# A change to a kernel

A Trainium2 kernel in Tile. Each change is traced through the code before it is run; then its result is given, and at the end why.

## The inputs

From the reference program:

~~~python
D_MODEL = 1024
BATCH = 1
SEQ = 256
DEPTH = 1
HEAD_DIM = 64
Q_BLOCK = 128
A_HEADS = 4
IDX_HEADS = 4
IDX_DIM = 32
DSA_TOPK = 256
B_HEADS = 4
N_NSA_KV = 6
CMP_BLOCK = 32
CMP_STRIDE = 16
CMP_HIDDEN = 256
SLC_BLOCK = 64
SLC_TOPN = 16
WINDOW = 512
FORCE_SCORE = 1e9
C_HEADS = 4
C_VDIM = 2 * HEAD_DIM
N_BUCKETS = 32
MAX_DISTANCE = 128
N_BIAS_HEADS = A_HEADS + B_HEADS + C_HEADS
N_EXPERTS = 32
TOP_K = 4
D_FF = D_MODEL
SWIGLU_LIMIT = 7.0
SWIGLU_ALPHA = 1.702
DN_ALPHA = (2 * DEPTH) ** 0.25
DN_BETA = (8 * DEPTH) ** -0.25
LN_EPS = 1e-5
A_W = A_HEADS * HEAD_DIM
B_W = B_HEADS * HEAD_DIM
C_W = C_HEADS * C_VDIM
IN_SIZES = (A_HEADS * HEAD_DIM, HEAD_DIM, HEAD_DIM,
            IDX_HEADS * IDX_DIM, IDX_DIM, IDX_HEADS,
            B_HEADS * HEAD_DIM, N_NSA_KV * HEAD_DIM, 3 * B_HEADS,
            C_HEADS * 2 * HEAD_DIM, C_HEADS * 2 * HEAD_DIM, C_W,
            3 * D_MODEL)
D_IN = sum(IN_SIZES)
kernel_name = "hybrid_dsa_nsa_diff_moe_deepnorm_adaln"
def setup_inputs(seed: int = 0) -> dict:
    key = jax.random.key(seed)
    ks = jax.random.split(key, 32)
    L, D = DEPTH, D_MODEL
    cmp_in = CMP_BLOCK * HEAD_DIM
    return {
        "x": _normal(ks[0], (BATCH, SEQ, D), 1.0),
        "c": _normal(ks[1], (BATCH, D), 1.0),
        "rel_bias": _normal(ks[2], (N_BUCKETS, N_BIAS_HEADS), 0.5),
        "mod_attn_w": _normal(ks[3], (L, D, 3 * D), 0.1 * D ** -0.5),
        "mod_attn_b": _normal(ks[4], (L, 3 * D), 0.02),
        "w_in": _normal(ks[5], (L, D, D_IN), D ** -0.5),
        "cmp_pos": _normal(ks[6], (L, 2, CMP_BLOCK, HEAD_DIM), 0.1),
        "cmp_w1": _normal(ks[7], (L, 2, cmp_in, CMP_HIDDEN), cmp_in ** -0.5),
        "cmp_w2": _normal(ks[8], (L, 2, CMP_HIDDEN, HEAD_DIM), CMP_HIDDEN ** -0.5),
        "diff_lambda": _normal(ks[9], (L, 4, HEAD_DIM), 0.1),
        "diff_norm_g": 1.0 + _normal(ks[10], (L, C_VDIM), 0.02),
        "w_branch_a": _normal(ks[11], (L, A_W, D), A_W ** -0.5),
        "w_branch_b": _normal(ks[12], (L, B_W, D), B_W ** -0.5),
        "w_branch_c": _normal(ks[13], (L, C_W, D), C_W ** -0.5),
        "w_out": _normal(ks[14], (L, D, D), DN_BETA * D ** -0.5),
        "ln1_g": 1.0 + _normal(ks[15], (L, D), 0.02),
        "ln1_b": _normal(ks[16], (L, D), 0.02),
        "mod_ffn_w": _normal(ks[17], (L, D, 3 * D), 0.1 * D ** -0.5),
        "mod_ffn_b": _normal(ks[18], (L, 3 * D), 0.02),
        "router_w": _normal(ks[19], (L, D, N_EXPERTS), D ** -0.5),
        "router_b": _normal(ks[20], (L, N_EXPERTS), 0.01),
        "exp_w_gu": _normal(ks[21], (L, N_EXPERTS, D, 2 * D_FF), D ** -0.5),
        "exp_b_gu": _normal(ks[22], (L, N_EXPERTS, 2 * D_FF), 0.02),
        "exp_w_down": _normal(ks[23], (L, N_EXPERTS, D_FF, D), DN_BETA * D_FF ** -0.5),
        "exp_b_down": _normal(ks[24], (L, N_EXPERTS, D), 0.02),
        "ln2_g": 1.0 + _normal(ks[25], (L, D), 0.02),
        "ln2_b": _normal(ks[26], (L, D), 0.02),
    }
def setup_inputs(seed=0):
    import zlib
    import numpy as np
    out = dict(_drawn_inputs(seed))
    spreads = {}
    factors = {'cmp_pos': 3.288,
     'diff_lambda': 5.356,
     'diff_norm_g': 6.158,
     'router_b': 4.155,
     'exp_b_gu': 8.0,
     'exp_b_down': 6.38,
     'ln2_g': 2.801,
     'ln2_b': 2.803}
    for name, (base, spread) in spreads.items():
        noise = np.random.default_rng([zlib.crc32(name.encode()), seed]).standard_normal(out[name].shape)
        drawn = base * np.exp(spread * noise) if base else spread * noise
        out[name] = __import__('jax').numpy.asarray(drawn.astype(out[name].dtype))
    for name, factor in factors.items():
        out[name] = (out[name] * factor).astype(out[name].dtype)
    return out
~~~

## The kernel

This version passes the check below. Parts that the changes do not touch are left out, as marked.

~~~python
import math
from contextlib import ExitStack
import numpy as np
import concourse.bass as bass
import concourse.tile as tile
from concourse import mybir
F32 = mybir.dt.float32
F32R = mybir.dt.float32r
I32 = mybir.dt.int32
AF = mybir.ActivationFunctionType
OP = mybir.AluOpType
AX = mybir.AxisListType
S = 256
D = 1024
NE = 32
LAM_INIT = 0.2
ALPHA = 2.0 ** 0.25
# ... lines 18 to 23 left out
RAW_BUFS = 5
AHEAD = 4
CONSTS = {}
def _constants():
# ... lines 28 to 46 left out
    at, arrays = 0, []
    for name, a in parts:
# ... lines 49 to 51 left out
        arrays.append(a)
# ... lines 53 to 64 left out
class Stream:
    def __init__(self, nc, pool, ahead):
        self.nc, self.pool, self.ahead = nc, pool, ahead
        self.todo, self.highs, self.lows, self.parts, self.at = [], 0, 0, {}, {}
        self.extra = None
    def raw(self, ap, n=2048):
        r = self.pool.tile([128, 2048], F32, tag="raw", name="raw", bufs=RAW_BUFS)
        self.nc.sync.dma_start(out=r[:, :n], in_=ap)
        return r
    def tile(self, tag, half=None):
        if self.extra is not None and half % 7 < 3:
            return self.extra.tile([128, 1024], F32R, tag=tag + "2", name=tag, bufs=3)
        return self.pool.tile([128, 1024], F32R, tag=tag, name=tag, bufs=4)
    def add(self, key, get, n=2048):
        self.at[key] = len(self.todo)
        self.todo.append((key, get, n))
    def high(self, last):
        while self.highs <= min(last, 2 * len(self.todo) - 1):
# ... lines 83 to 85 left out
            if s == 0:
                self.cur = self.raw(get(), n)
# ... lines 88 to 93 left out
    def low(self, last):
        while self.lows <= min(last, self.highs - 1):
            part = self.parts[self.lows]
            src, hi, _, m = part
# ... lines 98 to 104 left out
    def use(self, key, s):
# ... lines 106 to 108 left out
        _, hi, lo, m = self.parts.pop(h)
        return lambda a, w: (hi[:, a:a + w], lo[:, a:a + w])
def body(tc, A, taps=None):
    nc = tc.nc
    ctx = ExitStack()
    V, ACT, PE, POOL = nc.vector, nc.scalar, nc.tensor, nc.gpsimd
    with ctx:
        wp = ctx.enter_context(tc.tile_pool(name="w", bufs=1))
        cp = ctx.enter_context(tc.tile_pool(name="const", bufs=1))
        psp = ctx.enter_context(tc.tile_pool(name="ps", bufs=8, space=bass.MemoryType.PSUM))
        dp = ctx.enter_context(tc.tile_pool(name="dram", bufs=1, space=bass.MemoryType.DRAM))
        ctx.enter_context(tc.manual_schedule(engines={mybir.EngineType.PE, mybir.EngineType.SP, mybir.EngineType.Pool}))
        W = Stream(nc, wp, 3)
# ... lines 122 to 133 left out
        cst = cp.tile([128, A["cst"].shape[1]], F32, name="cst")
        def C(name, rows=128):
            at, n = CONSTS[name]
            return cst[:rows, at:at + n]
        eps = cp.tile([128, 1], F32, name="eps")
        V.memset(eps, EPS)
# ... lines 140 to 142 left out
        def s8(shape, name, dt=F32):
            return cp.tile(shape, dt, tag="s8", name=name, bufs=6)
        g2d = dp.tile([1, D], F32, name="g2d")
        p1 = ExitStack()
        with p1:
            q = p1.enter_context(tc.tile_pool(name="p1", bufs=1))
            def s4(name, shape=(128, D)):
                return q.tile(list(shape), F32, tag="s4", name=name, bufs=8)
            def s2(name, shape=(128, 512), dt=F32):
                return q.tile(list(shape), dt, tag="s2", name=name, bufs=11)
            def s1(name, shape):
                return q.tile(list(shape), F32, tag="s1", name=name, bufs=7)
            def s15(name, shape=(128, 384)):
                return q.tile(list(shape), F32, tag="s15", name=name, bufs=9)
# ... lines 157 to 159 left out
            POOL.dma_start(out=mb, in_=A["moda_b"])
            crow = s4("crow")
            nc.sync.dma_start(out=crow, in_=A["crow"].partition_broadcast(128))
            xT = s8([128, 8, S], "xT")
            moda = {0: W.raw(A["moda"][0])}
            nc.sync.dma_start(out=xT[:, 0:2], in_=A["xT"][:, 0:2])
            wg1 = {0: W.raw(A["wg1"][0], 1504)}
            srow = s4("srow")
            ACT.activation(srow, crow, AF.Tanh, scale=0.5)
# ... lines 169 to 177 left out
            POOL.memset(tab, 1.0)
            def small_loads():
                nc.sync.dma_start(out=ccol, in_=A["ccol"])
                nc.sync.dma_start(out=cst, in_=A["cst"])
                nc.sync.dma_start(out=tab[0:32], in_=A["rel"])
                nc.sync.dma_start(out=onehot, in_=A["onehot"])
                nc.sync.dma_start(out=pos, in_=A["cpos"])
                for dup in range(2):
                    nc.sync.dma_start(out=w2[:, :, :, dup], in_=A["cw2"])
                nc.sync.dma_start(out=dl, in_=A["dlam"].partition_broadcast(128))
                nc.sync.dma_start(out=gC, in_=A["dnorm"].partition_broadcast(128))
                nc.sync.dma_start(out=rw, in_=A["rw"])
                nc.sync.dma_start(out=rb, in_=A["rb"].partition_broadcast(128))
# ... lines 191 to 193 left out
            hh = s8([128, 8, S], "hh", F32R)
            hl = s8([128, 8, S], "hl", F32R)
            g1 = [ps() for _ in range(7)]
            g1w = {}
            def g1_prepare(k):
                r = moda.pop(k) if k in moda else W.raw(A["moda"][k])
                w = wg1.pop(k) if k in wg1 else W.raw(A["wg1"][k], 1504)
                if k in (2, 4, 6):
                    nc.sync.dma_start(out=xT[:, k:k + 2], in_=A["xT"][:, k:k + 2])
# ... lines 203 to 205 left out
                for s in (1, 0):
                    V.tensor_tensor_reduce(out=junk, in0=r[:, s * D:(s + 1) * D], in1=srow, scale=0.5,
# ... lines 208 to 211 left out
                ACT.activation(ht, xT[:, k], AF.Identity, scale=sc1[:, k:k + 1], bias=mod[:, k:k + 1])
                ACT.activation(hh[:, k], ht, AF.Copy)
                V.tensor_sub(hl[:, k], ht, hh[:, k].bitcast(F32))
                for half, pieces in enumerate((
# ... lines 216 to 220 left out
                )):
                    hi, lo = W.tile("hi"), W.tile("lo")
# ... lines 223 to 231 left out
            def g1_multiply(k):
                for half in range(2):
                    hi, lo = g1w.pop((k, half))
                    for n in range(7):
                        blk = 7 * half + n
                        o = g1[blk // 2][:, (blk % 2) * 256:(blk % 2) * 256 + 256]
                        c = slice(n * 128, (n + 1) * 128)
# ... lines 239 to 244 left out
            ACT.activation(scol, ccol, AF.Tanh, scale=0.5)
            V.scalar_tensor_tensor(scol, scol, 1.0, ccol, op0=OP.add, op1=OP.mult)
            V.tensor_scalar(scol, scol, 0.5, None, op0=OP.mult)
            W.add("u0", lambda: A["wu0"], 1664)
            for u in range(4):
                W.add(("c", u), lambda u=u: A["wck"][u] if u < 2 else A["wcv"][u - 2])
                W.add(("cmp", u), lambda u=u: A["cw1"][u // 2, u % 2])
            for u in range(12):
                W.add(("mg", u), lambda u=u: A["wmg"][u])
            for name, u in (("br", 0), ("br", 1), ("out", 0), ("br", 2), ("out", 1), ("br", 3), ("out", 2), ("out", 3)):
                W.add((name, u), lambda name=name, u=u: A["w" + name][u])
            W.ensure(2)
            qT = s8([128, 8, S], "qT")
# ... lines 258 to 265 left out
            ACT.activation(qT[:, 0], g1[0][:, 256:512], AF.Copy, scale=0.125)
# ... lines 267 to 272 left out
            POOL.dma_start(out=kv[64:128, 0, 0:255], in_=kvt[0:64, 0, 0:255])
            POOL.dma_start(out=kv[0:64, 1], in_=kvt[64:128, 1])
            ACT.activation(qT[:, 1:3], bank(1), AF.Copy, scale=0.125)
            V.tensor_copy(kT[:, 1:3], bank(6))
            ACT.activation(qT[:, 3:5], bank(2), AF.Copy, scale=0.125)
            ACT.activation(qT[:, 5:7], bank(3), AF.Copy, scale=0.125)
            vpad = s4("vpad", (128, 2, 448))
            POOL.memset(vpad, 0.0)
# ... lines 281 to 283 left out
            for s in range(2):
                w = W.use("u0", s)
                for i in range(2):
                    t = slice(i * 128, (i + 1) * 128)
# ... lines 288 to 296 left out
            POOL.dma_start(out=bd, in_=brow)
            POOL.dma_start(out=skew, in_=bd[:, None, :].to_broadcast([12, 128, 384]))
            src = skew[:]
            def bias_tile(f):
                t = s4("bias", (128, 4, 256))
                POOL.dma_start(out=t, in_=bass.AP(tensor=src.tensor, offset=src.offset + 127 + f * 4 * 128 * 384,
                                                  ap=[[383, 128], [128 * 384, 4], [1, 256]]))
                return t
            for i in range(2):
# ... lines 306 to 308 left out
                ACT.activation(bg[:, i], bb[i][:, 196:208].rearrange("p (h c) -> p h c", h=4), AF.Tanh, scale=0.5)
# ... lines 310 to 312 left out
            for h in range(4):
                b = ps()
                rows = slice(32 * h, 32 * h + 32)
                mm(b[:, 0:128], ix[rows, 0, 0:128], ix[rows, 1, 0:128], True, True, tile_position=(32 * h, 0))
                mm(b[:, 128:384], ix[rows, 0, 128:256], ix[rows, 1, :], True, True, tile_position=(32 * h, 0))
                t = s15("isc")
                ACT.activation(t, b[:, 0:384], AF.Relu, scale=32 ** -0.5)
                isc.append(t)
# ... lines 321 to 330 left out
            def take(rounds):
                for _ in range(rounds):
                    for i, wk in enumerate((work[:, 0:128], work[:, 128:384])):
                        V.max(out=m8[i], in_=wk)
                    for i, wk in enumerate((work[:, 0:128], work[:, 128:384])):
                        V.match_replace(out=wk, in_to_replace=m8[i], in_values=wk, imm_value=TAKEN)
            blks = []
            for j in range(2):
# ... lines 339 to 345 left out
                blks.append(bs)
            hb = ps()
            def compress(u):
                j, kh = divmod(u, 2)
                for s in range(2):
                    w = W.use(("cmp", u), s)
                    for k4 in range(4):
                        x = blks[j][:, 8 * kh + 4 * s + k4].rearrange("p r n -> p (r n)")
                        for n, part in enumerate(w(k4 * 256, 256)):
# ... lines 355 to 359 left out
            for u in range(2):
                for s in range(2):
                    w = W.use(("c", u), s)
# ... lines 363 to 373 left out
            for u in range(2):
                for s in range(2):
                    w = W.use(("c", 2 + u), s)
                    if u == 0:
                        ACT.activation(ckT[:, 2 * s:2 * s + 2], bk[s].rearrange("p (a t) -> p a t", a=2), AF.Copy)
                    for i in range(2):
                        t = slice(i * 128, (i + 1) * 128)
# ... lines 381 to 398 left out
            POOL.memset(hidv, 0.0)
            vc = s1("vc", (128, 2, 128))
            POOL.memset(vc, 0.0)
            Pc = s1("Pc", (128, 2, 4, 32))
            POOL.memset(Pc, 0.0)
# ... lines 404 to 408 left out
            def compressed_1():
# ... lines 410 to 413 left out
                ACT.activation(gt, gt, AF.Tanh, scale=math.sqrt(2.0 / math.pi))
# ... lines 415 to 430 left out
            def compressed_4():
                for e in range(2):
                    b = ps()
                    rows = slice(64 * e, 64 * e + 64)
                    for i in range(2):
                        for pr in range(2):
                            mm(b[:, i * 32 + pr * 16:i * 32 + pr * 16 + 15], qT[rows, 2 + pr, i * 128:(i + 1) * 128],
                               kc[rows, 0:15], True, True, tile_position=(64 * e, 0))
# ... lines 439 to 444 left out
                V.tensor_tensor(P3, P3, cm.rearrange("p i h -> p (i h)")[:, :, None].to_broadcast([128, 8, 15]),
                                OP.subtract)
                ACT.activation(P3, P3, AF.Exp)
            def compressed_5():
                V.tensor_reduce(cs, Pc[:, :, :, 0:15], axis=AX.X, op=OP.add)
                V.tensor_scalar(cs, cs, 1e-30, None, op0=OP.max)
                V.reciprocal(cs, cs)
# ... lines 452 to 459 left out
            tgx = s8([128, 4, 512], "tgx")
            gbank = {}
            def gate_half(u, s):
                w = W.use(("mg", u), s)
# ... lines 464 to 471 left out
            def gate_out(u):
                t = tgx[:, u] if u < 4 else s2("tg")
                ACT.activation(t, gbank.pop(u), AF.Tanh, scale=0.5)
                tg[u // 3, u % 3] = t
            R = {}
            def mod_row(r0, bias_row, done):
                state = {}
                def half(n):
                    if n == 0:
                        state["a"] = s4("acc")
                        POOL.memset(state["a"], 0.0)
                        POOL.dma_start(out=state["a"][0:1, :], in_=A["rows"][bias_row:bias_row + 1])
                    if n % 2 == 0:
                        state["r"] = W.raw(A["modg"][r0 + n // 2])
                    V.scalar_tensor_tensor(state["a"], state["r"][:, (n % 2) * D:(n % 2 + 1) * D], scol[:, n:n + 1],
                                           state["a"], op0=OP.mult, op1=OP.add)
                def total():
                    for n in range(2):
                        b = ps()
                        mm(b, C("ones"), state["a"][:, n * 512:(n + 1) * 512], True, True)
                        done(b, slice(n * 512, (n + 1) * 512))
                return [lambda n=n: half(n) for n in range(8)] + [total]
            def row(i):
                t = s4("row")
                POOL.dma_start(out=t, in_=A["rows"][i].partition_broadcast(128))
# ... lines 497 to 508 left out
            def gate2_done(b, c):
                if c.start == 0:
                    R["g2"] = s4("g2")
                V.tensor_scalar(R["g2"][:, c], b, 1.0, None, op0=OP.add)
                if c.start:
                    nc.sync.dma_start(out=g2d, in_=R["g2"][0:1])
            rowtasks = (mod_row(12, 3, gate2_done) + mod_row(0, 0, g1h_done) + mod_row(8, 2, scale_done)
                        + mod_row(4, 1, shift_done))
            oh = s8([128, 8, S], "oh", F32R)
            ol = s8([128, 8, S], "ol", F32R)
            LEFT, RIGHT = slice(0, 128), slice(128, 384)
# ... lines 520 to 522 left out
            def lam_begin():
                for e in range(2):
                    V.tensor_tensor_reduce(out=dj, in0=dl[:, e * 128:e * 128 + 64],
                                           in1=dl[:, e * 128 + 64:e * 128 + 128],
                                           scale=1.0, scalar=0.0, op0=OP.mult, op1=OP.add, accum_out=lam[:, e:e + 1])
                ACT.activation(lam, lam, AF.Exp)
            def lam_end():
                V.scalar_tensor_tensor(lam[:, 0:1], lam[:, 0:1], -1.0, lam[:, 1:2], op0=OP.mult, op1=OP.add)
                V.tensor_scalar(lam[:, 0:1], lam[:, 0:1], LAM_INIT, None, op0=OP.subtract)
                V.tensor_scalar(gC, gC, 1.0 - LAM_INIT, None, op0=OP.mult)
            class Map:
                def __init__(self, qb, base, kt, bt):
                    self.qb, self.base, self.kt, self.bt = qb, base, kt, bt
                def scores(self):
                    self.b = ps()
                    rows = slice(self.base, self.base + 64)
                    for i, a in SIDES:
                        mm(self.b[:, a], qT[rows, self.qb, i * 128:(i + 1) * 128], self.kt[rows, 0:128 * (i + 1)],
                           True, True, tile_position=(self.base, 0))
                def exps(self):
                    self.P = s15("P")
                    self.sm = q.tile([128, 2], F32, tag="sm", name="sm", bufs=6)
                    self.nm = q.tile([128, 2], F32, tag="nm", name="nm", bufs=6)
                    bt = self.bt()
                    for i, a in SIDES:
                        V.tensor_tensor_reduce(out=self.P[:, a], in0=self.b[:, a], in1=bt[i], scale=-1.0, scalar=-NEG,
                                               op0=OP.add, op1=OP.min, accum_out=self.nm[:, i:i + 1])
                        ACT.activation(self.P[:, a], self.P[:, a], AF.Exp, bias=self.nm[:, i:i + 1], scale=-1.0,
                                       accum_out=self.sm[:, i:i + 1])
                def weigh(self):
                    V.reciprocal(self.sm, self.sm)
                    self.factor()
                def factor(self):
                    for i, a in SIDES:
                        POOL.tensor_scalar(self.P[:, a], self.P[:, a], self.sm[:, i:i + 1], None, op0=OP.mult)
# ... lines 558 to 563 left out
            class PairMap(Map):
# ... lines 565 to 571 left out
                def product(self):
# ... lines 573 to 575 left out
                    a = slice(128 * self.v + 64 * (1 - self.e), 128 * self.v + 64 * (1 - self.e) + 128)
# ... lines 577 to 592 left out
            class Second(Map):
# ... lines 594 to 601 left out
                def product(self):
                    if self.h == 0:
                        oc.extend([ps(), ps()])
                    c = slice(self.h * 128, (self.h + 1) * 128)
# ... lines 606 to 610 left out
            bias = {1: bias_tile(1), 0: bias_tile(0)}
            combined = {}
            def combine(h):
                cb = s15("cb")
                POOL.tensor_tensor(cb[:, LEFT], bias[0][:, h, 128:256], work[:, LEFT], OP.add)
                POOL.tensor_tensor(cb[:, RIGHT], bias[0][:, h, 0:256], work[:, RIGHT], OP.add)
                combined[h] = cb
            def plain(f, h):
                return lambda: (bias[f][:, h, 128:256], bias[f][:, h, 0:256])
# ... lines 620 to 622 left out
            for pr in range(2):
                o = {}
                for n, (v, e) in enumerate(((1, 0), (1, 1), (2, 0), (2, 1))):
                    maps.append(PairMap(2 + pr, e, kT[:, v], plain(1, 2 * pr + e), v, o, n == 0, n == 3,
                                        bg[:, :, 2 * pr + e, v], 2 + pr))
            for pr in range(2):
                o = {}
                for e in range(2):
                    maps.append(PairMap(pr, e, kT[:, 0], chosen(2 * pr + e), 0, o, e == 0, e == 1, None, pr))
# ... lines 632 to 640 left out
            for h in range(4):
                before.setdefault(6 + h, []).append(lambda h=h: combine(h))
            before.setdefault(9, []).append(lambda: bias.__setitem__(2, bias_tile(2)))
            halves = [(u, s) for u in range(12) for s in range(2)]
            n_maps = len(maps)
            pending = None
            for step in range(n_maps + 4):
# ... lines 648 to 660 left out
                if halves:
                    u, s = halves.pop(0)
# ... lines 663 to 676 left out
            ACT.activation(ss, ss, AF.Sqrt, bias=eps[:], scale=1.0 / 128)
            V.reciprocal(ss, ss)
            on = [s2("on"), s2("on")]
            def rest(n):
                nonlocal pending
                for _ in range(n):
# ... lines 683 to 685 left out
                    if halves:
                        u, s = halves.pop(0)
# ... lines 688 to 693 left out
            for i in range(2):
                for h in range(4):
                    c = slice(h * 128, (h + 1) * 128)
                    V.scalar_tensor_tensor(on[i][:, c], oc[i][:, c], ss[:, i, h:h + 1], gC, op0=OP.mult, op1=OP.mult)
            rest(1)
            for i in range(2):
# ... lines 700 to 703 left out
                t = slice(i * 128, (i + 1) * 128)
                ACT.activation(oh[:, 4:8, t], b3, AF.Copy)
                V.tensor_sub(ol[:, 4:8, t], b3, oh[:, 4:8, t].bitcast(F32))
            rest(len(halves))
            rest(1)
            for u in range(12):
                W.add((0, u), lambda u=u: A["wexp"][0, u])
            yb, mt = {}, {}
            def branches(dq):
                banks = [ps(), ps(), ps()]
                for s in range(2):
                    w = W.use(("br", dq), s)
                    for g, (k0, k1) in enumerate(((0, 2), (2, 4), (4, 8))):
# ... lines 717 to 735 left out
            def output(dq):
# ... lines 737 to 739 left out
                w = [W.use(("out", dq), s) for s in range(2)]
                for i in range(2):
                    t = slice(i * 128, (i + 1) * 128)
# ... lines 743 to 760 left out
            h2T = s8([128, 8, S], "h2T")
            tokh = s8([128, 2, D], "tokh", F32R)
            tokl = s8([128, 2, D], "tokl", F32R)
            x1 = s8([128, 2, D], "x1")
            lg = sm("lg", (128, 2, 32))
            r_, h2_, st_ = [], [], []
            lgp = ps()
            for i in range(2):
                xr, r = s4("xr"), x1[:, i]
                POOL.dma_start(out=xr, in_=A["x"][i])
                r_.append((xr, r))
                st_.append([q.tile([128, w], F32, tag=f"st{w}", name=f"st{w}", bufs=2) for w in (12, 2, 2)])
            for i in range(2):
                xr, r = r_[i]
                st, mv, rs = st_[i]
                for n in range(2):
                    c = slice(n * 512, (n + 1) * 512)
                    V.tensor_mul(r[:, c], yo[i][n], R["g1h"][:, c])
                    V.scalar_tensor_tensor(r[:, c], xr[:, c], ALPHA, r[:, c], op0=OP.mult, op1=OP.add)
                    V.bn_stats(out=st[:, n * 6:n * 6 + 6], in_=r[:, c])
                V.bn_aggr(out=mv, in_=st)
                ACT.activation(rs[:, 0:1], mv[:, 1:2], AF.Sqrt, bias=eps[:])
                V.reciprocal(rs[:, 0:1], rs[:, 0:1])
                V.scalar_tensor_tensor(rs[:, 1:2], mv[:, 0:1], -1.0, rs[:, 0:1], op0=OP.mult, op1=OP.mult)
                ACT.activation(r, r, AF.Identity, bias=rs[:, 1:2], scale=rs[:, 0:1])
            for i in range(2):
                xr, r = r_[i]
# ... lines 788 to 790 left out
                h2_.append(h2)
# ... lines 792 to 812 left out
            V.tensor_tensor(ex, lg, v8[:, :, 0:1].to_broadcast([128, 2, 32]), OP.subtract)
# ... lines 814 to 831 left out
            V.reciprocal(es, es)
# ... lines 833 to 838 left out
            for i in range(2):
                POOL.tensor_tensor(x1[:, i], x1[:, i], R["ln1g"], OP.mult)
                POOL.tensor_tensor(x1[:, i], x1[:, i], R["ln1b"], OP.add)
        mp = ctx.enter_context(tc.tile_pool(name="moe", bufs=1))
        W.extra = mp
        ctx.enter_context(tc.manual_schedule(engines={mybir.EngineType.DVE, mybir.EngineType.Activation}))
        def t2k(name, bufs, dt=F32):
            return mp.tile([128, 512], dt, tag=name, name=name, bufs=bufs)
        def choose(sel, cols, iota, src, p):
            for i in range(2):
                POOL.tensor_scalar(sel[:, i, cols], C(iota), src[:, i, p:p + 1], None, op0=OP.is_equal)
        first, side, last, turn = {}, {}, {}, {}
        def at(table, t, f):
            table.setdefault(t, []).append(f)
# ... lines 853 to 855 left out
        class Group:
# ... lines 857 to 860 left out
            def choose(self):
                w, n = self.wide is not None, self.narrow is not None
                self.X = self.X or (s8([128, 8, 256], "X0", F32R),
                                    mp.tile([128, 8, 128], F32R, tag="X1", name="X1", bufs=2))
                self.sel = mp.tile([128, 2, 256], F32R, tag="sel", name="sel", bufs=2)
                self.selT = mp.tile([128, 2, 256], F32R, tag="selT", name="selT", bufs=2)
                self.wsl = mp.tile([128, 2], F32, tag="wsl", name="wsl", bufs=2)
                if w:
                    choose(self.sel, slice(0, 128), self.iota, self.src, self.wide)
                if n:
                    choose(self.sel, slice(128 * w, 128 * w + 128), "iota_dup", self.src, self.narrow)
            def gather(self, t, c2, s):
# ... lines 873 to 881 left out
                k = slice(2 * c2, 2 * c2 + 2)
# ... lines 883 to 901 left out
            def weights(self, t):
                n = len(self.cols)
                b = ps()
                for s, p in enumerate(self.cols):
# ... lines 906 to 918 left out
            def plan(self, t, gathers, rest):
                at(side, t, self.choose)
                for n, x in enumerate(gathers):
# ... lines 922 to 924 left out
        acc = []
        class Expert:
            def __init__(self, G, key, p, wide, bias, t0):
                self.G, self.key, self.wide, self.bias, self.t0 = G, key, wide, bias, t0
                self.slot = int(G.wide is not None and not wide)
                self.gm, self.th, self.act, self.fold, self.y = {}, {}, {}, {}, {}
            def step(self, h):
                u, s = divmod(h, 2)
                w = W.use((self.key, u), s)
                X, wide = self.G.X, self.wide
                if u < 8:
                    c, kh = divmod(u, 2)
                    if kh == 0 and s == 0:
                        self.b = ps()
                        mm(self.b, self.bias, bgu[:, c * 512:(c + 1) * 512], True, False)
# ... lines 940 to 952 left out
                else:
# ... lines 954 to 958 left out
                    for k2 in range(2):
                        hi, lo = w(k2 * 512, 512)
                        a = slice((2 * s + k2) * 128, (2 * s + k2 + 1) * 128)
                        st, end = (kh, s, k2) == (0, 0, 0), (kh, s, k2) == (1, 1, 1)
                        mm(y, ah[:, a], hi, st, False)
# ... lines 964 to 968 left out
            def gate(self, f, v, width, t):
                gm, th = self.gm[f], self.th[f] = t2k("gm", 2), t2k("th", 2)
                def begin():
                    V.tensor_scalar(gm[:, :width], v, 7.0, None, op0=OP.min)
                    ACT.activation(th[:, :width], gm[:, :width], AF.Tanh, scale=0.851)
# ... lines 974 to 1021 left out
            def leave(self, n):
# ... lines 1023 to 1025 left out
                at(side, t, lambda: ACT.activation(yh, y, AF.Copy, scale=wsl))
                at(side, t + 1, lambda: V.scalar_tensor_tensor(yl, y, wsl, yh.bitcast(F32), op0=OP.mult,
                                                               op1=OP.subtract))
                def scatter():
                    for i in range(2):
                        for yy in (yh, yl):
                            mm(acc[i][n], self.G.selT[:, self.slot, i * 128:(i + 1) * 128], yy, False, False)
                at(turn, t + 1, scatter)
        def sweep(experts, total, base):
            for t in range(total + 2):
                run(first, t)
                W.high(base + t + AHEAD + 1)
                run(side, t)
                W.low(base + t + AHEAD)
# ... lines 1040 to 1045 left out
        key = mp.tile([128, 32], F32, name="key")
        kj = mp.tile([128, 32], F32, name="kj")
        kcol = mp.tile([128, 2], F32, name="kcol")
        perm = mp.tile([128, 32], F32, name="perm")
        permr = mp.tile([128, 2, 32], F32R, name="permr")
        one0 = mp.tile([128, 1], F32R, name="one0")
        order = mp.tile([1, 33], I32, name="order")
        ppT = mp.tile([64, S], F32, name="ppT")
        pq = mp.tile([128, 2, 64], F32, name="pq")
        bgu = s8([64, 2048], "bgu", F32R)
        bdn = mp.tile([64, D], F32, tag="gacc", name="bdn")
        V.tensor_copy(one0, C("id32")[:, 0:1])
        bgr = s8([64, 2048], "bgr")
        for s in range(2):
            POOL.dma_start(out=bgr[32 * s:32 * s + 32, :], in_=A["bgu"])
        POOL.dma_start(out=bdn[32:64, 0:D], in_=A["bdn"])
        ACT.activation(bgu, bgr, AF.Copy)
        V.tensor_sub(bgu[32:64], bgr[32:64], bgu[32:64].bitcast(F32))
        def sort_1():
            V.scalar_tensor_tensor(key, cnt, 32.0, C("key"), op0=OP.mult, op1=OP.add)
            V.scalar_tensor_tensor(kj, key, 1.0, C("id32"), op0=OP.mult, op1=OP.mult, accum_out=kcol[:, 0:1])
            V.scalar_tensor_tensor(kj, key, kcol[:, 0:1], C("ones")[:, 0:32], op0=OP.is_gt, op1=OP.mult,
                                   accum_out=kcol[:, 1:2])
            V.tensor_scalar(perm, C("iota32"), kcol[:, 1:2], None, op0=OP.is_equal)
            V.tensor_copy(permr[:, 0], perm)
            V.tensor_scalar(permr[:, 1], perm, 0.5, None, op0=OP.mult)
            V.tensor_reduce(order[:, 32:33], cnt[0:1, :], axis=AX.X, op=OP.max)
        def sort_2():
            b = ps()
            mm(b[0:1, 0:32], C("row", 32), perm[0:32], True, True)
            z = ps()
            for i in range(2):
                PE.transpose(z[:64, i * 128:(i + 1) * 128], pp[:, i], C("ident"))
            def out():
                V.tensor_copy(order[:, 0:32], b[0:1, 0:32])
                ACT.activation(ppT, z[:64, 0:256], AF.Copy)
            at(side, 1, out)
        def sort_3():
            for s in range(2):
                b = ps()
                rows = slice(32 * s, 32 * s + 32)
                for i in range(2):
                    mm(b[:, i * 32:i * 32 + 32], ppT[rows, i * 128:(i + 1) * 128], perm[rows], True, True,
                       tile_position=(32 * s, 0))
                at(side, 3, lambda s=s, b=b: V.tensor_copy(pq[:, :, 32 * s:32 * s + 32],
                                                           b[:, 0:64].rearrange("p (i e) -> p i e", i=2)))
        def sort_4():
            acc.extend([[ps(), ps()], [ps(), ps()]])
            for i in range(2):
                for n in range(2):
                    mm(acc[i][n], ppT[32:64, i * 128:(i + 1) * 128], bdn[32:64, n * 512:(n + 1) * 512], True, False,
                       tile_position=(32, 0))
        at(side, 0, sort_1)
        at(turn, 0, sort_2)
        at(turn, 2, sort_3)
        at(turn, 4, sort_4)
        def rank_of(p):
            return nc.sync.value_load(order[0:1, p:p + 1], min_val=0, max_val=NE - 1)
        def add_units(key, p):
            state = {}
            def get(u):
                if "r" not in state:
                    state["r"] = rank_of(p)
                return A["wexp"][bass.ds(state["r"], 1), u].rearrange("a p c -> p (a c)")
            for u in range(12):
                W.add((key, u), lambda u=u: get(u))
        groups = [G0] + [Group(pq, a, a + 15) for a in range(1, 16)] + [Group(pq, None, 31)]
        places = [(G0, 0, True)]
        for G in groups[1:]:
            if G.wide is not None:
                places.append((G, G.wide, True))
            if G.narrow is not None:
                places.append((G, G.narrow, False))
        experts = []
        for n, (G, p, wide) in enumerate(places):
            if n:
                add_units(p, p)
            col = one0[0:64] if n == 0 else permr[0:64, 0 if wide else 1, p:p + 1]
            experts.append(Expert(G, p, p, wide, col.to_broadcast([64, 128]), 24 * n))
        for n, (G, p, wide) in enumerate(places):
            nxt = groups.index(G) + 1
            if nxt < len(groups) and (n == 0 or not wide):
                t = 24 * n
                if n == 0:
                    groups[nxt].plan(t + 4, [t + x for x in (6, 8, 10, 12, 14, 16, 18, 20)], t + 29)
# ... lines 1131 to 1136 stand in the diff
                add_units(("more", p), p)
                G = Group(pq, p, None, "iota_hi")
                G.X = groups[15].X
# ... lines 1140 to 1167 stand in the diff
    o = {}
    x = f["x"][0]
    o["x"] = c(x.reshape(2, 128, D))
    o["xT"] = c(x.T.reshape(8, 128, S).transpose(1, 0, 2))
    o["crow"] = c(f["c"].reshape(D))
    o["ccol"] = c(f["c"].reshape(8, 128).T)
    ma = f["mod_attn_w"][0]
    o["moda"] = c(ma[:, :2048].T.reshape(2, 8, 128, D).transpose(1, 2, 0, 3).reshape(8, 128, 2048))
    o["moda_b"] = c(f["mod_attn_b"][0, :2048].reshape(16, 128).T)
    mf = f["mod_ffn_w"][0]
    rows_w = [ma[:, 2048:], mf[:, :1024], mf[:, 1024:2048], mf[:, 2048:]]
    o["modg"] = c(np.concatenate([w.reshape(4, 2, 128, D).transpose(0, 2, 1, 3).reshape(4, 128, 2048) for w in rows_w]))
    bf = f["mod_ffn_b"][0]
    o["rows"] = c(np.stack([f["mod_attn_b"][0, 2048:], bf[:1024], bf[1024:2048], bf[2048:],
                            f["ln1_g"][0], f["ln1_b"][0], f["ln2_g"][0], f["ln2_b"][0]]))
    w = f["w_in"][0]
    at = np.cumsum([0, 256, 64, 64, 128, 32, 4, 256, 384, 12, 512, 512, 512, 3072])
    aq, ak, av, iq, ik, iw, bq, bkv, bg, cq, ck, cv, mg = [w[:, a:b] for a, b in zip(at[:-1], at[1:])]
    kvs = [bkv[:, i * 64:(i + 1) * 64] for i in range(6)]
    o["wg1"] = c(np.concatenate([iq, aq, bq, cq, kvs[0], kvs[1], ik, ak, kvs[2], kvs[4]], 1).reshape(8, 128, 1504))
    def kmaj(a):
        return a.reshape(-1, 128, a.shape[1]).transpose(1, 0, 2).reshape(128, -1)
    o["wu0"] = c(kmaj(np.concatenate([av, kvs[3], kvs[5], iw, bg], 1)))
    o["wck"] = c(np.stack([kmaj(ck[:, u * 256:(u + 1) * 256]) for u in range(2)]))
    o["wcv"] = c(np.stack([kmaj(cv[u * 512:(u + 1) * 512]) for u in range(2)]))
    o["wmg"] = c(np.stack([kmaj(mg[:, g * D + d * 256:g * D + d * 256 + 256]) for d in range(4) for g in range(3)]))
    o["cpos"] = c(f["cmp_pos"][0].reshape(2, 16, 128).transpose(2, 0, 1))
    o["cw1"] = c(f["cmp_w1"][0].reshape(2, 2, 8, 128, 256).transpose(0, 1, 3, 2, 4).reshape(2, 2, 128, 2048))
    o["cw2"] = c(f["cmp_w2"][0].reshape(2, 2, 128, 64).transpose(2, 0, 1, 3))
    o["dlam"] = c(f["diff_lambda"].reshape(256))
    o["dnorm"] = c(f["diff_norm_g"].reshape(128))
    wb = np.concatenate([f["w_branch_a"][0], f["w_branch_b"][0], f["w_branch_c"][0]])
    o["wbr"] = c(np.stack([kmaj(wb[:, d * 256:(d + 1) * 256]) for d in range(4)]))
    o["wout"] = c(np.stack([kmaj(f["w_out"][0][d * 256:(d + 1) * 256]) for d in range(4)]))
    o["rel"] = c(f["rel_bias"])
    o["onehot"] = _buckets()
    o["cst"] = _constants()
    o["rw"] = c(f["router_w"][0].reshape(8, 128, 32).transpose(1, 0, 2))
    o["rb"] = c(f["router_b"].reshape(32))
    o["bgu"] = c(f["exp_b_gu"][0].reshape(32, 2, 512, 2).transpose(0, 1, 3, 2).reshape(32, 2048))
    o["bdn"] = c(f["exp_b_down"][0])
    wx = np.empty((NE, 12, 128, 4, 512), np.float32)
    wx[:, :8] = f["exp_w_gu"][0].reshape(NE, 2, 4, 128, 2, 512, 2).transpose(0, 4, 6, 1, 3, 2, 5).reshape(NE, 8, 128, 4, 512)
    wx[:, 8:] = f["exp_w_down"][0].reshape(NE, 2, 4, 128, 2, 512).transpose(0, 1, 4, 3, 2, 5).reshape(NE, 4, 128, 4, 512)
    o["wexp"] = wx.reshape(NE, 12, 128, 2048)
    return o
def kernel(**inputs):
    import concourse.bacc as _bacc
    import concourse.tile as _tile
    from concourse.bass_utils import run_bass_kernel_spmd as _run
    nc = _bacc.Bacc("TRN2", target_bir_lowering=False, num_devices=1)
    arrays, aps = {}, {}
    for name, a in layouts(inputs).items():
        arrays[f"in_{name}"] = a
        aps[name] = nc.dram_tensor(f"in_{name}", a.shape, mybir.dt.from_np(a.dtype), kind="ExternalInput").ap()
    aps["out"] = nc.dram_tensor("out", (2, 128, D), F32, kind="ExternalOutput").ap()
    with _tile.TileContext(nc) as tc:
        body(tc, aps)
    r = _run(nc, [arrays], core_ids=[0])
    return r.results[0]["out"].reshape(1, S, D)
~~~

## The check

Each version is built for the chip and then run in the instruction-level simulator with its race detector on. The run must end, and the outputs must be finite and agree with the reference within bounds. A version can fail by a data race, a semaphore race, a deadlock, NaN or inf, wrong values, a read of memory that it has not written, or a refusal by the build. The simulator fills memory that was never written with NaN and refuses most reads of bytes that still belong to an earlier tile. Tile gives a tile its slot at its first write; tiles of one tag take their slots in the order in which the code first writes them, while other ready work may be reordered; a deadlock over slots is found when the kernel is built.

## Change 1, to the kernel above

~~~diff
--- before.py
+++ after.py
@@ -1131,6 +1131,12 @@
                 else:
                     groups[nxt].plan(t - 4, [t + x for x in (0, 2, 4, 6, 8, 10, 12, 14)], t + 29)
         sweep(experts, 24 * len(experts), 2 * W.at[0, 0])
+        lnr = s8([128, 2048], "lnr")
+        lng, lnb = lnr[:, :D], lnr[:, D:]
+        nc.sync.dma_start(out=lng, in_=A["rows"][6].partition_broadcast(128))
+        nc.sync.dma_start(out=lnb, in_=A["rows"][7].partition_broadcast(128))
+        g2 = mp.tile([128, D], F32, tag="gacc", name="g2")
+        nc.sync.dma_start(out=g2, in_=g2d.partition_broadcast(128))
         most = nc.values_load(order[0:1, 32:33], min_val=0, max_val=S)
         with tc.If(most > CAP):
             for p in range(8):
@@ -1140,28 +1146,38 @@
                 G.now()
                 more = Expert(G, ("more", p), p, True, permr[0:64, 0, p:p + 1].to_broadcast([64, 128]), 0)
                 sweep([more], 24, 2 * W.at[("more", p), 0])
-        g2 = mp.tile([128, D], F32, tag="gacc", name="g2")
-        nc.sync.dma_start(out=g2, in_=g2d.partition_broadcast(128))
-        lnr = W.pool.tile([128, 2048], F32, tag="raw", name="raw", bufs=RAW_BUFS)
-        lng, lnb = lnr[:, :D], lnr[:, D:]
-        nc.sync.dma_start(out=lng, in_=A["rows"][6].partition_broadcast(128))
-        nc.sync.dma_start(out=lnb, in_=A["rows"][7].partition_broadcast(128))
-        for i in range(2):
-            r = W.pool.tile([128, 2048], F32, tag="raw", name="raw", bufs=RAW_BUFS)[:, :D]
-            st, mv, rs = (mp.tile([128, w], F32, tag=f"st{w}", name=f"st{w}", bufs=2) for w in (12, 2, 2))
-            for n in range(2):
-                c = slice(n * 512, (n + 1) * 512)
-                V.tensor_mul(r[:, c], acc[i][n], g2[:, c])
-                V.scalar_tensor_tensor(r[:, c], x1[:, i, c], ALPHA, r[:, c], op0=OP.mult, op1=OP.add)
-                V.bn_stats(out=st[:, n * 6:n * 6 + 6], in_=r[:, c])
-            V.bn_aggr(out=mv, in_=st)
-            ACT.activation(rs[:, 0:1], mv[:, 1:2], AF.Sqrt, bias=eps[:])
-            V.reciprocal(rs[:, 0:1], rs[:, 0:1])
-            V.scalar_tensor_tensor(rs[:, 1:2], mv[:, 0:1], -1.0, rs[:, 0:1], op0=OP.mult, op1=OP.mult)
-            ACT.activation(r, r, AF.Identity, bias=rs[:, 1:2], scale=rs[:, 0:1])
-            V.tensor_mul(r, r, lng)
-            V.tensor_add(r, r, lnb)
-            nc.sync.dma_start(out=A["out"][i], in_=r)
+        rr = [W.pool.tile([128, 2048], F32, tag="raw", name="raw", bufs=RAW_BUFS)[:, :D] for _ in range(2)]
+        st, mv, rs = ([mp.tile([128, w], F32, tag=t, name=t, bufs=2) for _ in range(2)]
+                      for t, w in (("st", 12), ("mv", 2), ("rs", 2)))
+        halves = (slice(0, 512), slice(512, 1024))
+        def add(i, n):
+            r, c = rr[i], halves[n]
+            V.tensor_mul(r[:, c], acc[i][n], g2[:, c])
+            V.scalar_tensor_tensor(r[:, c], x1[:, i, c], ALPHA, r[:, c], op0=OP.mult, op1=OP.add)
+            V.bn_stats(out=st[i][:, n * 6:n * 6 + 6], in_=r[:, c])
+        def spread(i):
+            V.bn_aggr(out=mv[i], in_=st[i])
+            ACT.activation(rs[i][:, 0:1], mv[i][:, 1:2], AF.Sqrt, bias=eps[:])
+        add(0, 0)
+        add(0, 1)
+        spread(0)
+        add(1, 0)
+        V.reciprocal(rs[0][:, 0:1], rs[0][:, 0:1])
+        V.scalar_tensor_tensor(rs[0][:, 1:2], mv[0][:, 0:1], -1.0, rs[0][:, 0:1], op0=OP.mult, op1=OP.mult)
+        add(1, 1)
+        spread(1)
+        for c in halves:
+            r = rr[0][:, c]
+            ACT.activation(r, r, AF.Identity, bias=rs[0][:, 1:2], scale=rs[0][:, 0:1])
+            POOL.tensor_tensor(r, r, lng[:, c], OP.mult)
+            POOL.tensor_tensor(r, r, lnb[:, c], OP.add)
+        V.reciprocal(rs[1][:, 0:1], rs[1][:, 0:1])
+        for n, c in enumerate(halves):
+            r = rr[1][:, c]
+            V.scalar_tensor_tensor(r, r, mv[1][:, 0:1], lng[:, c], op0=OP.subtract, op1=OP.mult)
+            V.scalar_tensor_tensor(r, r, rs[1][:, 0:1], lnb[:, c], op0=OP.mult, op1=OP.add)
+            nc.sync.dma_start(out=A["out"][0][:, c], in_=rr[0][:, c])
+            nc.scalar.dma_start(out=A["out"][1][:, c], in_=r)
 def layouts(inp):
     f = {k: np.asarray(v) for k, v in inp.items()}
     c = np.ascontiguousarray
~~~

### Trace

**1. The diff, hunk by hunk.**
- Hunk 1, before `most = nc.values_load(...)`: `lnr = s8([128, 2048], "lnr")` (tag `s8`, 6 slots of 8 KiB per partition), two SP DMAs into its halves, `g2` (tag `gacc`, pool `mp`) and one SP DMA from `g2d`.
- Hunk 2, after the `tc.If`: the old `g2` and the `raw`-tag `lnr` go; so does the loop over `i`.
- Two `raw` tiles `rr`; tags `st`, `mv`, `rs`, two slots each, replace `st12` and `st2`.
- `add` and `spread` reorder the DVE and ACT work. Block 0 ends with ACT and two Pool operations per half; block 1 ends with two DVE operations per half.
- The output leaves in four half-width DMAs, two on SP and two on ACT.

**2. Is an `s8` slot free for `lnr`?** At that point the live tiles are those which the `If` still uses or the tail reads: `x1` (tail), `tokh` and `tokl` (names of the gather's source; its lines 873 to 881 are left out, so they are counted as live), `bgu` (`mm(self.b, self.bias, bgu[...])` in `Expert.step`), and the X0 of group 15, since `G.X = groups[15].X`. That makes five. `bgr` has its last reads at `ACT.activation(bgu, bgr, ...)` and `V.tensor_sub`, so it is dead.

Running the groups: group 1 takes an X0, group 2 another, and each later one needs the slot of the group two earlier. Four fixed tiles plus two X0 tiles make six. Group 15 holds one and group 16 (`Group(pq, None, 31)`) the other.

The X0 of group 16 is named by nothing in the printed `If` part. Its last reader is the last ordinary expert. So `lnr` can take that slot: `x1`, `tokh`, `tokl`, `bgu`, X0 of 15, `lnr` = 6.

**3. Does it depend on rotating to the oldest slot?** The X0 tiles of sixteen groups already pass through while `x1` and `bgu` stay live, which a strict rotation over six could not do; slots come from a free pool. The five live tiles are not in the way.

**4. Does the wait for that slot close a cycle?** The first write of `lnr` is a DMA on SP, in a manual schedule. SP waits for PE to finish reading X0 of group 16. PE's last expert needs weights whose loads `W.high` issued on SP inside `sweep`, ahead of the new DMA. Nothing PE needs before that release stands behind the new DMA on SP. The waiting goes one way only.

**5. Is the other writer of those bytes ordered?** X0 was written by the gather and read by LDWEIGHTS or matmul; the `lnr` write follows the tile's release, which depends on all accessors. The race question closes on that release.

**6. `g2` moved across the `If`.** Tag `gacc` has one slot, held by `bdn`. The printed reads of `bdn` are in `sort_4`, run at turn 4; `g2` comes after the whole sweep. A `gacc` tile made inside the `If` would now wait for `g2`, whose last read lies after it. Among the printed lines only `bdn` and `g2` carry that tag; `choose` uses `sel`, `selT`, `wsl`, `X1`, and `gate` uses `gm`, `th`. Lines 940 to 952 and 974 to 1021 are left out. No printed line makes the conflict.

The source `g2d` is written by `nc.sync.dma_start(out=g2d, in_=R["g2"][0:1])` long before, as a DRAM tile, so its read is ordered by Tile and not by queue position.

**7. Can the `If` body write `lnr` or `g2`?** Its experts write `raw`, `hi`, `lo`, `mp` tiles and the group's X. `lnr` sits in a different slot from X0 of 15. Both branches leave the bytes intact.

**8. Raw slots.** Before, three `raw` tiles came after the `If`; now two, out of five. The first write of `rr[0]` is DVE's `V.tensor_mul(r[:, c], acc[i][n], g2[:, c])`, and of `rr[1]` the same line in `add(1, 0)`: same order as the calls. Older raw tiles are released by the splitting engines before.

**9. Space.** `st2` with two slots becomes `mv` and `rs` with two each: two more 32-byte slots, 64 bytes. The whole sum cannot be formed from the printed lines; growth is small.

**10. Names.** `halves` is rebound from a list to a tuple; the closure `rest` reads it, but its last call is in phase one. The generator for `st, mv, rs` yields three lists, and `t` stays local to it. `add` and `spread` have no printed earlier owner in `body`. `rr[i][:, c]` is 128 x 512, matching `lng[:, c]`, `g2[:, c]` and each PSUM bank `acc[i][n]`.

**11. Arithmetic, block 0.** DVE order: `add(0,0)`, `add(0,1)`, `bn_aggr`, `add(1,0)`, reciprocal, then `rs[1] = -mean * rstd`. ACT's Identity gives `x*rstd - mean*rstd`; Pool multiplies by row 6 and adds row 7, which `layouts` fills with `ln2_g` and `ln2_b`. Both statistics halves precede `bn_aggr`. The reciprocal follows ACT's Sqrt through Tile's dependency, though `add(1, 0)` stands between.

**12. Arithmetic, block 1.** `(r - mean) * g`, then `* rstd + b`. The result is `(r - mean)*rstd*g + b`, the same function. `mv[1]` and `rs[1]` are not overwritten, having separate tags and slots; `rs[1][:, 1:2]` is never written and never read.

**13. Engines and memories.** Pool touches only `rr` and `lnr`, both SBUF; the Trainium skill bars it from PSUM alone here. DVE's one PSUM input per instruction is `acc[i][n]`, the other is SBUF. Inputs start at partition 0, so no quadrant mismatch arises. PE is finished with `acc` when DVE reads it, by dependency of the scatter matmuls.

**14. Output DMAs.** On SP, each half of block 0 waits for Pool's second operation; on ACT, each half of block 1 waits for DVE. The Trainium skill says that DMAs issued from either queue share engines without order between them, but the four destinations are disjoint and nothing reads them again. ACT's two DMAs stand after its Identity operations in program order, and DVE's last reciprocal needs only the earlier Sqrt, so no loop forms.

**15. Weighing.** No printed line gives a fault. The riskiest new access is the DMA into `lnr` ahead of the `If`, with the `s8` slots exactly filled; `G.X = groups[15].X` keeps 15's tile and leaves 16's free. The residue is an unseen use of `gacc` or of `s8` in the left-out expert lines, which would stall slot allocation. The forecast is a pass.

Verdict before the run: it passes the check (chance of passing: 82 in 100).

### Result

The version passed the check.

## Why change 1 passed

A near version deadlocked:

~~~text
DeadlockException: Deadlock detected!
Tile st2_17551 (needed by I-17559, InstBNStatsAggregate from kernel.py::1158) is waiting for a slot of tag 'st2' (without tag= or offset=, a tile's tag is its name) of pool 'moe' (bufs=2); all of that tag's slots are held by st2_17539, st2_17540.
If the tiles on a line above must be live at the same time, raise bufs= for their tag or give some of them another tag.
  line 1235, in kernel: with _tile.TileContext(nc) as tc:
~~~

From that version to this one:

~~~diff
--- before.py
+++ after.py
@@ -1147,31 +1147,36 @@
                 more = Expert(G, ("more", p), p, True, permr[0:64, 0, p:p + 1].to_broadcast([64, 128]), 0)
                 sweep([more], 24, 2 * W.at[("more", p), 0])
-        r_ = []
-        for i in range(2):
-            r = W.pool.tile([128, 2048], F32, tag="raw", name="raw", bufs=RAW_BUFS)[:, :D]
-            st, mv, rs = (mp.tile([128, w], F32, tag=f"st{w}", name=f"st{w}", bufs=2) for w in (12, 2, 2))
-            for n in range(2):
-                c = slice(n * 512, (n + 1) * 512)
-                V.tensor_mul(r[:, c], acc[i][n], g2[:, c])
-                V.scalar_tensor_tensor(r[:, c], x1[:, i, c], ALPHA, r[:, c], op0=OP.mult, op1=OP.add)
-                V.bn_stats(out=st[:, n * 6:n * 6 + 6], in_=r[:, c])
-            V.bn_aggr(out=mv, in_=st)
-            ACT.activation(rs[:, 0:1], mv[:, 1:2], AF.Sqrt, bias=eps[:])
-            r_.append((r, mv, rs))
-        for i in range(2):
-            r, mv, rs = r_[i]
-            V.reciprocal(rs[:, 0:1], rs[:, 0:1])
-            if i == 0:
-                V.scalar_tensor_tensor(rs[:, 1:2], mv[:, 0:1], -1.0, rs[:, 0:1], op0=OP.mult, op1=OP.mult)
-            for n in range(2):
-                c = slice(n * 512, (n + 1) * 512)
-                if i == 0:
-                    ACT.activation(r[:, c], r[:, c], AF.Identity, bias=rs[:, 1:2], scale=rs[:, 0:1])
-                    POOL.tensor_tensor(r[:, c], r[:, c], lng[:, c], OP.mult)
-                    POOL.tensor_tensor(r[:, c], r[:, c], lnb[:, c], OP.add)
-                else:
-                    V.scalar_tensor_tensor(r[:, c], r[:, c], mv[:, 0:1], lng[:, c], op0=OP.subtract, op1=OP.mult)
-                    V.scalar_tensor_tensor(r[:, c], r[:, c], rs[:, 0:1], lnb[:, c], op0=OP.mult, op1=OP.add)
-                (nc.sync if i else nc.scalar).dma_start(out=A["out"][i][:, c], in_=r[:, c])
+        rr = [W.pool.tile([128, 2048], F32, tag="raw", name="raw", bufs=RAW_BUFS)[:, :D] for _ in range(2)]
+        st, mv, rs = ([mp.tile([128, w], F32, tag=t, name=t, bufs=2) for _ in range(2)]
+                      for t, w in (("st", 12), ("mv", 2), ("rs", 2)))
+        halves = (slice(0, 512), slice(512, 1024))
+        def add(i, n):
+            r, c = rr[i], halves[n]
+            V.tensor_mul(r[:, c], acc[i][n], g2[:, c])
+            V.scalar_tensor_tensor(r[:, c], x1[:, i, c], ALPHA, r[:, c], op0=OP.mult, op1=OP.add)
+            V.bn_stats(out=st[i][:, n * 6:n * 6 + 6], in_=r[:, c])
+        def spread(i):
+            V.bn_aggr(out=mv[i], in_=st[i])
+            ACT.activation(rs[i][:, 0:1], mv[i][:, 1:2], AF.Sqrt, bias=eps[:])
+        add(0, 0)
+        add(0, 1)
+        spread(0)
+        add(1, 0)
+        V.reciprocal(rs[0][:, 0:1], rs[0][:, 0:1])
+        V.scalar_tensor_tensor(rs[0][:, 1:2], mv[0][:, 0:1], -1.0, rs[0][:, 0:1], op0=OP.mult, op1=OP.mult)
+        add(1, 1)
+        spread(1)
+        for c in halves:
+            r = rr[0][:, c]
+            ACT.activation(r, r, AF.Identity, bias=rs[0][:, 1:2], scale=rs[0][:, 0:1])
+            POOL.tensor_tensor(r, r, lng[:, c], OP.mult)
+            POOL.tensor_tensor(r, r, lnb[:, c], OP.add)
+        V.reciprocal(rs[1][:, 0:1], rs[1][:, 0:1])
+        for n, c in enumerate(halves):
+            r = rr[1][:, c]
+            V.scalar_tensor_tensor(r, r, mv[1][:, 0:1], lng[:, c], op0=OP.subtract, op1=OP.mult)
+            V.scalar_tensor_tensor(r, r, rs[1][:, 0:1], lnb[:, c], op0=OP.mult, op1=OP.add)
+            nc.sync.dma_start(out=A["out"][0][:, c], in_=rr[0][:, c])
+            nc.scalar.dma_start(out=A["out"][1][:, c], in_=r)
 def layouts(inp):
     f = {k: np.asarray(v) for k, v in inp.items()}
~~~

The most fragile place is the small statistics tiles. Interleaving the blocks makes block 0's tiles live while block 1 first writes its own.

The deciding line is `for t, w in (("st", 12), ("mv", 2), ("rs", 2))` with `bufs=2`. Each tag has two tiles for two slots, so no first write waits for a release.

The near version used `tag=f"st{w}"` for widths `(12, 2, 2)`, so `mv` and `rs` shared `st2`: four tiles for two slots. The message says `st2_17539` and `st2_17540` held both, likely block 0's `mv` and `rs`. `st2_17551`, needed by the `InstBNStatsAggregate`, is likely block 1's `mv`. Block 0's last readers stood in the second loop: DVE's last read of `mv` was behind that `bn_aggr` in DVE's manual order, and ACT's Identity, the last reader of `rs`, needed the value which that same DVE line writes, so neither slot could be freed.

The kernel before the change used the same shared tag safely: block 0's last reads of `mv` and `rs` came before block 1's first writes.

The new order alone would not have sufficed (not run): under a shared tag block 1's Sqrt would want the slot of `rs[0]`, which the later Identity on ACT still reads.

The rule, from the message: tiles that must be live together need enough `bufs` or different tags.

On a chip. No chip run of this version is shown, and a pass in the simulator leaves that open.

The trace in hindsight. The outcome was right, but the weight lay on `lnr`. Step 12's "having separate tags and slots" touches the deciding point only for overwriting; step 9 counts those slots only as space. No step asked whether block 1 must wait for a slot held by block 0.

Step 11 is false in "then `rs[1] = -mean * rstd`": the line writes `rs[0][:, 1:2]`.

Steps 2 to 5 rest on left-out lines: whether group 16, `Group(pq, None, 31)`, ever writes its X0 is not printed, and a tile takes a slot at its first write. Step 6 likewise leaves unseen uses of `gacc` open. The pass settles that neither `lnr` nor `g2` deadlocks in the build; it does not show which `s8` slot `lnr` took.

To carry over. When a change interleaves two blocks that ran one after the other, count per tag the tiles live at once against `bufs`, and check whether the reader that frees a slot stands behind the waiting write in a manually ordered engine.
